# A change to a kernel

A Trainium2 kernel in Tile for eight cores. Each change is traced through the code before it is run; then its result is given, and at the end why.

## The inputs

From the reference program:

~~~python
D_MODEL = 1024
BATCH = 1
SEQ = 512
DEPTH = 1
ATTN_HEADS = 8
HEAD_DIM = 64
ATTN_WIDTH = ATTN_HEADS * HEAD_DIM
LRU_WIDTH = D_MODEL - ATTN_WIDTH
LRU_BLOCKS = 8
LRU_BLOCK_DIM = LRU_WIDTH // LRU_BLOCKS
MIX_WIDTH = ATTN_WIDTH + LRU_WIDTH
IN_WIDTH = 4 * ATTN_WIDTH + 2 * LRU_WIDTH
MOBA_BLOCK = 256
MOBA_TOPK = 3
QUERY_CHUNK = 8
CONV_WIDTH = 4
LRU_C = 8.0
ROPE_THETA = 10000.0
EPS = 1e-6
kernel_name = "hymba_moba_rglru_block"
_drawn_inputs = setup_float32
def setup_float32(seed: int = 0) -> dict:
    key = jax.random.key(0)
    ks = jax.random.split(key, 20)
    f32 = jnp.float32
    nrm = lambda k, shape, s: jax.random.normal(k, shape, f32) * s
    u = jax.random.uniform(ks[13], (DEPTH, LRU_WIDTH), f32, 0.9, 0.999)
    a0 = u ** (1.0 / LRU_C)
    lru_lambda = jnp.log(a0) - jnp.log1p(-a0)
    return {
        "x": nrm(ks[0], (BATCH, SEQ, D_MODEL), 1.0),
        "c": nrm(ks[1], (BATCH, D_MODEL), 1.0),
        "w_mod": nrm(ks[2], (DEPTH, D_MODEL, 3 * D_MODEL), 0.5 * D_MODEL ** -0.5),
        "b_mod": nrm(ks[3], (DEPTH, 3 * D_MODEL), 0.01),
        "norm_gain": 1.0 + nrm(ks[4], (DEPTH, D_MODEL), 0.02),
        "w_in": nrm(ks[5], (DEPTH, D_MODEL, IN_WIDTH), D_MODEL ** -0.5),
        "conv_w": nrm(ks[6], (DEPTH, CONV_WIDTH, LRU_WIDTH), CONV_WIDTH ** -0.5),
        "conv_b": nrm(ks[7], (DEPTH, LRU_WIDTH), 0.01),
        "w_rgate": nrm(ks[8], (DEPTH, LRU_BLOCKS, LRU_BLOCK_DIM, LRU_BLOCK_DIM), LRU_BLOCK_DIM ** -0.5),
        "b_rgate": nrm(ks[9], (DEPTH, LRU_BLOCKS, LRU_BLOCK_DIM), 0.01),
        "w_igate": nrm(ks[10], (DEPTH, LRU_BLOCKS, LRU_BLOCK_DIM, LRU_BLOCK_DIM), LRU_BLOCK_DIM ** -0.5),
        "b_igate": nrm(ks[11], (DEPTH, LRU_BLOCKS, LRU_BLOCK_DIM), 0.01),
        "lru_lambda": lru_lambda,
        "attn_out_gain": 1.0 + nrm(ks[14], (DEPTH, ATTN_WIDTH), 0.02),
        "lru_out_gain": 1.0 + nrm(ks[15], (DEPTH, LRU_WIDTH), 0.02),
        "w_out": nrm(ks[16], (DEPTH, MIX_WIDTH, D_MODEL), MIX_WIDTH ** -0.5),
        "final_gain": 1.0 + nrm(ks[17], (D_MODEL,), 0.02),
    }
def setup_float32(seed=0):
    import zlib
    import numpy as np
    out = dict(_drawn_inputs(seed))
    spreads = {}
    factors = {'b_mod': 6.109,
     'norm_gain': 8.0,
     'conv_b': 8.0,
     'w_rgate': 2.699,
     'b_rgate': 64.0,
     'b_igate': 64.0,
     'attn_out_gain': 34.192,
     'lru_out_gain': 32.214,
     'final_gain': 8.583}
    for name, (base, spread) in spreads.items():
        noise = np.random.default_rng([zlib.crc32(name.encode()), seed]).standard_normal(out[name].shape)
        drawn = base * np.exp(spread * noise) if base else spread * noise
        out[name] = __import__('jax').numpy.asarray(drawn.astype(out[name].dtype))
    for name, factor in factors.items():
        out[name] = (out[name] * factor).astype(out[name].dtype)
    return out
def setup_inputs():
    return {k: jnp.asarray(v).astype(jnp.bfloat16) for k, v in setup_float32(0).items()}
~~~

## The kernel

This version passes the check below.

~~~python
import math
import numpy as np
from concourse import mybir, bass
from concourse.libnrt import PhysicalAddress, logical_to_physical_core_id
from concourse.replica_groups import get_dma_mask_from_physical
F = mybir.dt.float32
B = mybir.dt.bfloat16
H = mybir.dt.float16
A = mybir.AluOpType
AF = mybir.ActivationFunctionType
AX = mybir.AxisListType
ET = mybir.EngineType
ALL = ("core_a", "core_b", "hbm")
GROUPS = [list(range(8))]
def input_shard_spec():
    return {
        "conv_w": (None, None, ALL),
        "conv_b": (None, ALL),
        "w_rgate": (None, ALL, None, None),
        "b_rgate": (None, ALL, None),
        "w_igate": (None, ALL, None, None),
        "b_igate": (None, ALL, None),
        "lru_lambda": (None, ALL),
        "attn_out_gain": (None, ALL),
        "lru_out_gain": (None, ALL),
    }
def rope_table():
    pos = np.arange(512, dtype=np.float32)
    inv = 10000.0 ** (-np.arange(0, 64, 2, dtype=np.float32) / 64)
    ang = (pos[:, None] * inv[None, :].astype(np.float32)).T
    c, s = np.cos(ang), np.sin(ang)
    t = np.stack([np.concatenate([c, c, c, c]), np.concatenate([s, -s, s, -s])], 1)
    return np.ascontiguousarray(t.reshape(128, 1024)).astype(np.float16)
def kernel(tc, ins, outs):
    nc = tc.nc
    v, s, g, t, sp = nc.vector, nc.scalar, nc.gpsimd, nc.tensor, nc.sync
    out = outs[0]
    with (
        tc.sbuf_pool(name="sb", bufs=1) as pool,
        tc.tile_pool(name="ps", bufs=8, space=bass.MemoryType.PSUM) as pp,
        tc.manual_schedule(engines={ET.PE, ET.Activation, ET.DVE, ET.Pool, ET.SP}),
    ):
        def T(name, shape, dt):
            return pool.tile(shape, dt, name=name)
        def P(name, shape, dt=F):
            return pp.tile(shape, dt, name=name, tag="b")
        x = [T(f"x{j}", [128, 1024], B) for j in range(4)]
        sm = T("sm", [32, 128], B)
        prm = T("prm", [8, 64], B)
        prm2 = T("prm2", [2, 64], B)
        bg = T("bg", [8, 128], B)
        wm = T("wm", [128, 8, 256], B)
        wg1 = T("wxv", [128, 8, 2, 64], B)
        wg2 = T("wqk", [128, 8, 2, 64], B)
        wg3 = T("wzz", [128, 8, 2, 64], B)
        rope = T("rope", [128, 2, 512], H)
        rt = nc.inline_tensor(rope_table())
        wmg = T("wmg", [128, 8, 128], B)
        wgb = T("wgb", [128, 2, 128], B)
        xres = T("xres", [128, 2, 256], B)
        fgb = T("fgb", [128, 256], B)
        wo = T("wo", [128, 8, 1024], B)
        mod = T("mod", [128, 2], F)
        def wload(w, i, grp):
            sp.dma_start(
                out=w[:, :, i, :],
                in_=ins["w_in"][0, :, bass.ds(pid * 64 + grp * 512, 64)].rearrange("(k p) c -> p k c", p=128),
            )
        pid = sp.partition_id()
        def xload(e, j):
            e.dma_start(out=x[j][:], in_=ins["x"][0, j * 128:(j + 1) * 128, :])
        xload(s, 0)
        s.dma_start(out=sm[0:8, :], in_=ins["c"][0].rearrange("(k p) -> k p", p=128))
        xload(s, 1)
        xload(sp, 2)
        s.preload_act_table_set("natural_log_exp_and_others")
        sp.dma_start(out=wm[:], in_=ins["w_mod"][0, :, bass.ds(pid * 256, 256)].rearrange("(k p) c -> p k c", p=128))
        xload(sp, 3)
        wload(wg1, 0, 4)
        wload(wg1, 1, 2)
        sp.dma_start(out=prm[0:4, :], in_=ins["conv_w"][0])
        sp.dma_start(out=prm[4:5, :], in_=ins["conv_b"][:, :])
        sp.dma_start(out=prm[5:6, :], in_=ins["b_rgate"][0])
        sp.dma_start(out=prm[6:7, :], in_=ins["b_igate"][0])
        sp.dma_start(out=prm[7:8, :], in_=ins["lru_lambda"][:, :])
        big = [T(f"big{q}", [128, 8, 256], B) for q in range(2)]
        ones = T("ones", [128, 512], B)
        ident = T("ident", [128, 128], B)
        identh = T("identh", [128, 128], H)
        perm = T("perm", [128, 128], H)
        maskq = T("maskq", [128, 128], B)
        maskk = T("maskk", [128, 128], B)
        zer = T("zer", [128, 128], B)
        istk = T("istk", [128, 64], H)
        half2 = T("half2", [128, 2], B)
        onesf = T("onesf", [32, 64], F)
        mixs = [T(f"mixs{q}", [128, 8, 18], F) for q in range(2)]
        pair = T("pair", [128, 128], F)
        eps = T("eps", [128, 1], F)
        one1 = T("one1", [128, 1], F)
        lnh = T("lnh", [128, 1], F)
        tiny = T("tiny", [128, 1], F)
        mhalf = T("mhalf", [128, 1], F)
        v1 = T("v1", [128, 4, 128], B)
        xl = T("xl", [64, 515], B)
        NEG = -1.0e30
        v.memset(ones[:], 1.0)
        v.memset(zer[:], 0.0)
        g.affine_select(ident[:], ones[:, 0:128], [[-1, 128]], A.is_equal, 0.0, base=0, channel_multiplier=1)
        g.dma_start(out=sm[8:16, :], in_=ins["norm_gain"][0].rearrange("(k p) -> k p", p=128))
        g.dma_start(out=sm[16:32, :], in_=ins["b_mod"][0, 0:2048].rearrange("(k p) -> k p", p=128))
        v.memset(mhalf[:], -0.5)
        v.memset(eps[:], 1e-6)
        v.memset(one1[:], 1.0)
        v.memset(tiny[:], 1e-24)
        v.memset(lnh[:], math.log(0.5))
        v.memset(wgb[:], 0.0)
        v.memset(xl[:, 0:3], 0.0)
        v.memset(v1[:, :, 64:128], 1.0)
        qT = T("qT", [128, 512], H)
        kT = T("kT", [128, 512], H)
        v.memset(qT[64:128, :], 0.0)
        v.memset(kT[64:128, :], 0.0)
        v.memset(half2[:], 0.0)
        v.memset(half2[0:64, 0:1], 1.0)
        v.memset(half2[64:128, 1:2], 1.0)
        v.memset(onesf[:], 1.0)
        v.tensor_copy(identh[:], ident[:])
        pv = perm[:].rearrange("p (a b c) -> p a b c", a=2, b=2)
        iv = ident[:].rearrange("p (a b c) -> p a b c", a=2, b=2)
        for b in range(2):
            v.tensor_copy(pv[:, :, b, :], iv[:, :, 1 - b, :])
        v.tensor_tensor(istk[:], ident[:, 0:64], ident[:, 64:128], A.add)
        v.tensor_tensor(pair[:].rearrange("p (a b) -> p a b", a=4), istk[:, None, 0:32].to_broadcast([128, 4, 32]),
                        istk[:, None, 32:64].to_broadcast([128, 4, 32]), A.add)
        g.affine_select(maskq[:], zer[:], [[-1, 128]], A.is_ge, NEG, base=0, channel_multiplier=1)
        g.affine_select(maskk[:], zer[:], [[1, 128]], A.is_ge, NEG, base=0, channel_multiplier=-1)
        def warm(n, w=128):
            p = P("warm", [128, w])
            for _ in range(n):
                t.matmul(p[:], ones[:, 0:128], ones[:, 0:w], start=True, stop=True)
        xT = T("xT", [128, 8, 512], H)
        hT = T("hT", [128, 8, 512], H)
        ssA = T("ssA", [128, 4], F)
        ssB = T("ssB", [128, 4], F)
        ssx = T("ssx", [128, 4], F)
        rstd = T("rstd", [128, 4], F)
        junkA = T("junkA", [128, 512], B)
        junkB = T("junkB", [128, 512], B)
        tps, dgs = {}, {}
        cf = T("cf", [128, 8], F)
        ce = T("ce", [128, 8], F)
        cd1 = T("cd1", [128, 8], F)
        cr = T("cr", [128, 8], F)
        cact = T("cact", [128, 8], H)
        smt = T("smt", [128, 32], F)
        pm = T("pm", [128, 8], F)
        def sq(j):
            c = slice(j, j + 1)
            s.activation(junkA[:], x[j][:, 0:512], AF.Square, accum_out=ssA[:, c])
            v.scalar_tensor_tensor(junkB[:], x[j][:, 512:1024], 1.0, x[j][:, 512:1024], A.mult, A.mult, accum_out=ssB[:, c])
        def ss(j):
            c = slice(j, j + 1)
            v.tensor_scalar(ssx[:, c], ssA[:, c], ssB[:, c], 1024e-6, A.add, A.add)
            g.tensor_tensor(rstd[:, c], ssx[:, c], mhalf[:], A.pow)
        def dg(j):
            dgs[j] = T(f"dg{j}", [128, 128], H)
            v.tensor_scalar(dgs[j][:], ident[:], rstd[:, j:j + 1], 32.0, A.mult, A.mult)
        def xt(j):
            for h in range(2):
                tps[j, h] = P(f"xp{j}{h}", [128, 4, 128])
                for k in range(4):
                    kk = h * 4 + k
                    t.matmul(tps[j, h][:, k, :], x[j][:, kk * 128:(kk + 1) * 128], dgs[j][:], start=(k == 0), stop=(k == 3), skip_group_check=True)
        def xe(j, h, e):
            (e.copy if e is s else e.tensor_copy)(xT[:, 4 * h:4 * h + 4, j * 128:(j + 1) * 128], tps[j, h][:])
        modx = T("modx", [128, 8, 2], F)
        mod_exchange = tc.collective(replica_groups=GROUPS, shared_outs=[modx[:]], sems=1, stream="mod")
        mcc = mod_exchange.__enter__()
        def gate_rows(i, h):
            g.dma_start(out=wgb[h * 64:(h + 1) * 64, i, h * 64:(h + 1) * 64], in_=ins[("w_rgate", "w_igate")[i]][0, 0])
        cT_p = P("cT", [128, 8], B)
        gate_rows(0, 0)
        gate_rows(0, 1)
        warm(18)
        t.transpose(cT_p[:], sm[0:8, :], ident[0:8, 0:8])
        smt_p = P("smtp", [128, 32], B)
        warm(12)
        sq(0)
        v.tensor_scalar(cf[:], cT_p[:], -80.0, None, A.max)
        s.activation(ce[:], cf[:], AF.Exp, scale=-1.0)
        ss(0)
        sq(1)
        v.tensor_scalar(cd1[:], ce[:], 1.0, None, A.add)
        dg(0)
        gate_rows(1, 0)
        xt(0)
        warm(6)
        ss(1)
        v.reciprocal(cr[:], cd1[:])
        sq(2)
        v.tensor_tensor(cact[:], cf[:], cr[:], A.mult)
        dg(1)
        gate_rows(1, 1)
        xt(1)
        warm(3)
        v.memset(prm2[0:1, 0:1], 0.0)
        xe(0, 0, s)
        xe(0, 1, s)
        ss(2)
        mod_p = P("modp", [128, 2])
        for m in range(2):
            for k in range(8):
                t.matmul(mod_p[:, m:m + 1], wm[:, k, m * 128:(m + 1) * 128], cact[:, k:k + 1], start=(k == 0), stop=(k == 7), skip_group_check=True)
        v.tensor_copy(mod[:], mod_p[:])
        mcc.remote_dma_broadcast_einops(modx[:], mod[:], remote_sem=mcc.sems[0], repeat="R p f -> S p R f")
        mcc.wait_inc(mcc.sems[0], 16, acquire=[modx[:]])
        mod_exchange.__exit__(None, None, None)
        t.transpose(smt_p[:], sm[:], ident[0:32, 0:32])
        dg(2)
        xt(2)
        warm(8)
        v.tensor_copy(smt[:], smt_p[:])
        xe(1, 0, s)
        sq(3)
        xe(1, 1, s)
        ss(3)
        pm_p = P("pmp", [128, 8])
        cd = T("cd", [64, 4, 64], B)
        sp.dma_start(out=prm2[0:1, :], in_=ins["attn_out_gain"][:, :])
        wload(wg2, 0, 0)
        wload(wg2, 1, 1)
        sp.dma_start(out=rope[:].rearrange("p b c -> p (b c)"), in_=rt[:])
        wload(wg3, 0, 3)
        wload(wg3, 1, 5)
        sp.dma_start(out=prm2[1:2, :], in_=ins["lru_out_gain"][:, :])
        sp.dma_start(out=bg[:], in_=ins["b_mod"][0, 2048:3072].rearrange("(k p) -> k p", p=128))
        sp.dma_start(out=wmg[:], in_=ins["w_mod"][0, :, bass.ds(pid * 128 + 2048, 128)].rearrange("(k p) c -> p k c", p=128))
        for r in range(0, 8, 2):
            for h in range(2):
                sp.dma_start(
                    out=wo[h * 64:(h + 1) * 64, r:r + 2, :],
                    in_=ins["w_out"][0, h * 512 + r * 64:h * 512 + (r + 2) * 64, :].rearrange("(r p) c -> p r c", p=64),
                )
        for w in range(4):
            for q in range(2):
                sp.dma_start(out=xres[w * 32:(w + 1) * 32, q, :], in_=ins["x"][0, bass.ds(pid * 32 + q * 256, 32), w * 256:(w + 1) * 256])
            sp.dma_start(out=fgb[w * 32:(w + 1) * 32, :], in_=ins["final_gain"][None, w * 256:(w + 1) * 256].to_broadcast([32, 256]))
        lam = pm[:, 7:8]
        lab = T("lab", [128, 1], F)
        lex = T("lex", [128, 1], F)
        lln = T("lln", [128, 1], F)
        lmx = T("lmx", [128, 1], F)
        spl = T("spl", [128, 1], F)
        c4 = T("c4", [128, 1], F)
        hb = T("hb", [128, 2], F)
        g5 = T("g5", [128, 1], F)
        mm = T("mm", [128, 16], F)
        G = T("G", [128, 8], F)
        halves = [slice(0, 256), slice(256, 512)]
        v.tensor_tensor(mm[:], modx[:].rearrange("p r f -> p (r f)"), smt[:, 16:32], A.add)
        v.scalar_tensor_tensor(G[:], mm[:, 8:16], 1.0, smt[:, 8:16], A.add, A.mult)
        def modulate(e, ks, eng):
            for k in ks:
                if eng is s:
                    s.activation(hT[:, k, halves[e]], xT[:, k, halves[e]], AF.Identity, scale=G[:, k:k + 1], bias=mm[:, k:k + 1])
                else:
                    eng.tensor_scalar(hT[:, k, halves[e]], xT[:, k, halves[e]], G[:, k:k + 1], mm[:, k:k + 1], A.mult, A.add)
        banks = {}
        for name, shape, dt in (
            ("xv0", [128, 256], F), ("qk0", [128, 256], F), ("xv1", [128, 256], F), ("qk1", [128, 256], F),
            ("cp", [128, 256], F), ("gnp", [128, 2], F), ("qrp0", [64, 256], F), ("krp0", [128, 256], F),
            ("zz", [128, 512], F), ("gp0", [128, 256], F), ("gp1", [128, 256], F), ("S1", [128, 256], F),
            ("S0", [128, 128], F), ("vtp", [128, 4, 64], B), ("qrp1", [64, 256], F), ("krp1", [128, 256], F),
            ("OT1", [128, 256], F), ("ST1", [128, 2, 128], F), ("ST0", [128, 1, 128], F), ("S3", [128, 512], F),
            ("S2", [128, 384], F), ("ST3", [128, 4, 128], F), ("ST2", [128, 3, 128], F), ("gtp", [128, 1], F),
            ("bcp1", [128, 32], F), ("OT0", [128, 256], F), ("ssp0", [32, 8, 2], F), ("bgT", [128, 8], B),
            ("gbp", [128, 2, 128], F), ("wrm", [128, 512], F), ("bcp0", [128, 32], F), ("Y0", [128, 256], F),
            ("fp0", [128, 1], F), ("ssp1", [32, 8, 2], F), ("Y1", [128, 256], F), ("fp1", [128, 1], F),
        ):
            banks[name] = P(name, shape, dt)
        def proj(p, w, ks=range(8), c=slice(0, 512)):
            wf = w[:].rearrange("p k a b -> p k (a b)")
            for k in ks:
                t.matmul(p[:], wf[:, k, :], hT[:, k, c], start=(k == 0), stop=(k == 7))
        def keep(n, w=512):
            for _ in range(n):
                t.matmul(banks["wrm"][:, 0:w], ones[:, 0:128], ones[:, 0:w], start=True, stop=True)
        lo, hi = slice(0, 64), slice(64, 128)
        mA = [T(f"mA{e}", [128, 256], H) for e in range(2)]
        mB = [T(f"mB{e}", [128, 256], H) for e in range(2)]
        th = T("th", [128, 2, 256], F)
        L = T("L", [128, 256], F)
        aa = T("aa", [128, 256], F)
        a2 = T("a2", [128, 256], F)
        tt = T("tt", [128, 256], F)
        gx = T("gx", [128, 256], B)
        ww = T("ww", [128, 256], F)
        vT = T("vT", [64, 512], B)
        xc = T("xc", [128, 256], B)
        gsb = T("gsb", [128, 1], F)
        gx8 = T("gx8", [128, 8, 1], F)
        thz = T("thz", [128, 512], F)
        sz = [T(f"sz{e}", [128, 256], B) for e in range(2)]
        lw = T("lw", [128, 256], F)
        nn = T("nn", [128, 256], B)
        u = T("u", [128, 256], B)
        ah = [T(f"ah{e}", [128, 256], F) for e in range(2)]
        rec = [T(f"rec{e}", [64, 256], F) for e in range(2)]
        lrc = [T(f"lrc{e}", [64, 256], F) for e in range(2)]
        sqm = [T(f"sqm{e}", [128, 256], B) for e in range(2)]
        mrs = [T(f"mrs{e}", [128, 8, 18], F) for e in range(2)]
        PTs, Ds = {}, {}
        def ropev(e):
            v.tensor_tensor(mA[e][:], banks[f"qk{e}"][:], rope[:, 0, halves[e]], A.mult)
            v.tensor_tensor(mB[e][:], banks[f"qk{e}"][:], rope[:, 1, halves[e]], A.mult)
        def ropep(e):
            qp, kp = banks[f"qrp{e}"], banks[f"krp{e}"]
            for i, (a, b) in enumerate(((identh, mA[e]), (perm, mB[e]))):
                t.matmul(qp[:], a[:, 0:64], b[:], start=(i == 0), stop=(i == 1), skip_group_check=True)
                t.matmul(kp[64:128, :], a[:, 64:128], b[:], start=(i == 0), stop=(i == 1), skip_group_check=True)
        def ropee(e):
            s.copy(qT[0:64, halves[e]], banks[f"qrp{e}"][:])
            v.tensor_copy(kT[0:64, halves[e]], banks[f"krp{e}"][64:128, :])
        def smm(j):
            n = (j + 1) * 128
            S = banks[f"S{j}"]
            t.matmul(S[:], qT[:, j * 128:n], kT[:, 0:n], start=True, stop=False)
            t.matmul(S[:, j * 128:n], ident[:], maskq[:], start=False, stop=True)
        def dmx(j, e):
            mx = T(f"mx{j}", [128, 1], F)
            v.reduce_max(mx[:], banks[f"S{j}"][:], AX.X)
            Ds[j] = T(f"D{j}", [128, 128], B)
            e.tensor_scalar(Ds[j][:], ident[:], mx[:], -1.0, A.mult, A.mult)
        def stmm(j):
            n = (j + 1) * 128
            ST = banks[f"ST{j}"]
            for i in range(j + 1):
                t.matmul(ST[:, i, :], kT[:, i * 128:(i + 1) * 128], qT[:, j * 128:n], start=(i == 0), stop=False, skip_group_check=True)
            t.matmul(ST[:, j, :], ident[:], maskk[:], start=False, stop=False, skip_group_check=True)
        def stm(j):
            t.matmul(banks[f"ST{j}"][:], ones[:, 0:128], Ds[j][:, None, :].to_broadcast([128, j + 1, 128]), start=False, stop=True, skip_group_check=True)
        def ex(j):
            PTs[j] = T(f"PT{j}", [128, j + 1, 128], B)
            s.activation(PTs[j][:], banks[f"ST{j}"][:], AF.Exp, scale=0.125)
        def omm(j):
            c = slice((j % 2) * 128, (j % 2) * 128 + 128)
            for i in range(j + 1):
                t.matmul(banks[f"OT{j // 2}"][:, c], v1[:, i, :], PTs[j][:, i, :], start=(i == 0), stop=(i == j), skip_group_check=True)
        def lnl(e):
            s.activation(lrc[e][:], banks[f"OT{e}"][64:128, :], AF.Ln)
        def recl(e):
            s.activation(rec[e][:], lrc[e][:], AF.Exp, scale=-1.0)
        def norml(e):
            v.tensor_tensor(ah[e][lo, :], banks[f"OT{e}"][0:64, :], rec[e][:], A.mult)
        def mixed(e):
            v.scalar_tensor_tensor(mixs[e][:].bitcast(B)[:, :, 0:32], ah[e][:].rearrange("p (a b) -> p a b", a=8), g5[:],
                                   sz[e][:].rearrange("p (a b) -> p a b", a=8), A.mult, A.mult)
        def square(e):
            s.activation(sqm[e][:], ah[e][:], AF.Square)
        def scan(e):
            p = slice(e * 64, e * 64 + 64)
            v.tensor_tensor_scan(ah[e][hi, :], aa[p, :], u[p, :], 0.0 if e == 0 else ah[0][hi, 255:256], A.mult, A.add)
        def stat(e):
            for d in range(8):
                t.matmul(banks[f"ssp{e}"][:, d, :], sqm[e][:, d * 32:(d + 1) * 32], half2[:], start=True, stop=True, skip_group_check=True)
        modulate(0, (3, 6), g)
        modulate(0, (0, 1), v)
        dg(3)
        xt(3)
        warm(2)
        xe(2, 0, s)
        xe(2, 1, s)
        modulate(0, (2, 4, 5, 7), v)
        proj(banks["xv0"], wg1, c=halves[0])
        for h in range(2):
            t.matmul(pm_p[h * 64:(h + 1) * 64, :], prm[:], ident[0:8, 0:8], start=True, stop=True, skip_group_check=True)
        xe(3, 0, s)
        xe(3, 1, v)
        s.copy(xl[:, 3:259], banks["xv0"][0:64, :])
        modulate(1, (3, 6), g)
        modulate(1, (2, 5), s)
        modulate(1, (0, 1), v)
        v.tensor_copy(pm[:], pm_p[:])
        v.scalar_tensor_tensor(lab[:], lam, -1.0, lam, A.mult, A.max)
        modulate(1, (4, 7), v)
        s.activation(lex[:], lab[:], AF.Exp, scale=-1.0)
        s.activation(lln[:], lex[:], AF.Ln, bias=one1[:])
        s.preload_act_table_set("exp_and_others")
        for k in range(4):
            g.tensor_scalar(cd[:, k, :], ident[0:64, 0:64], pm[0:64, k:k + 1], None, A.mult)
        for q in range(2):
            g.memset(mixs[q][:, :, 16:18], 0.0)
        g.memset(big[0][:], 0.0)
        proj(banks["qk0"], wg2, c=halves[0])
        proj(banks["xv1"], wg1, c=halves[1])
        s.copy(xl[:, 259:515], banks["xv1"][0:64, :])
        ropev(0)
        ropep(0)
        proj(banks["qk1"], wg2, c=halves[1])
        ropee(0)
        v.tensor_scalar(lmx[:], lam, -1.0, 0.0, A.mult, A.max)
        v.tensor_tensor(spl[:], lln[:], lmx[:], A.add)
        v.tensor_scalar(c4[:], spl[:], 4.0, None, A.mult)
        v.tensor_scalar(hb[:], pm[:, 5:7], 0.5, None, A.mult)
        cp = banks["cp"]
        for k in range(4):
            for h in range(2):
                t.matmul(cp[h * 64:(h + 1) * 64, :], cd[:, k, :], xl[:, k + 256 * h:k + 256 * h + 256], start=(k == 0), stop=(k == 3), skip_group_check=True)
        gn_p = banks["gnp"]
        for h in range(2):
            t.matmul(gn_p[h * 64:(h + 1) * 64, :], prm2[:], ident[0:2, 0:2], start=True, stop=True, skip_group_check=True)
        s.copy(vT[:, 0:256], banks["xv0"][64:128, :])
        s.copy(vT[:, 256:512], banks["xv1"][64:128, :])
        ropev(1)
        s.activation(xc[:], cp[:], AF.Identity, bias=pm[:, 4:5])
        smm(1)
        smm(0)
        ropep(1)
        gp = [banks["gp0"], banks["gp1"]]
        for i in range(2):
            t.matmul(gp[i][:], wgb[:, i, :], xc[:], start=True, stop=True)
        proj(banks["zz"], wg3, range(0, 2))
        ropee(1)
        s.activation(th[:, 0, :], gp[0][:], AF.Tanh, scale=0.5, bias=hb[:, 0:1])
        s.activation(th[:, 1, :], gp[1][:], AF.Tanh, scale=0.5, bias=hb[:, 1:2])
        dmx(1, v)
        v.tensor_scalar(L[:], th[:, 0, :], 1.0, c4[:], A.add, A.mult)
        dmx(0, v)
        g.memset(big[1][:], 0.0)
        s.activation(tt[:], L[:], AF.Tanh)
        s.activation(a2[:], L[:], AF.Exp, scale=-2.0)
        s.activation(aa[:], L[:], AF.Exp, scale=-1.0)
        proj(banks["zz"], wg3, range(2, 5))
        stmm(1)
        stm(1)
        stmm(0)
        stm(0)
        ex(1)
        ex(0)
        proj(banks["zz"], wg3, range(5, 8))
        s.activation(thz[:], banks["zz"][:], AF.Tanh, scale=0.5)
        s.preload_act_table_set("natural_log_exp_and_others")
        smm(3)
        smm(2)
        vt_p = banks["vtp"]
        for j in range(4):
            t.transpose(vt_p[:, j, :], vT[:, j * 128:(j + 1) * 128], ident[0:64, 0:64])
        stmm(3)
        stmm(2)
        for h in range(2):
            v.tensor_scalar(g5[h * 64:(h + 1) * 64, :], gn_p[h * 64:(h + 1) * 64, h:h + 1], 0.5, None, A.mult)
        v.scalar_tensor_tensor(gx[:], th[:, 1, :], 1.0, xc[:], A.add, A.mult)
        v.scalar_tensor_tensor(ww[:], a2[:], 1.0, tt[:], A.add, A.mult)
        dmx(3, v)
        v.tensor_copy(v1[:, :, 0:64], vt_p[:])
        dmx(2, v)
        for k in range(8):
            t.matmul(banks["gtp"][:], wmg[:, k, :], cact[:, k:k + 1], start=(k == 0), stop=(k == 7))
        stm(3)
        omm(1)
        omm(0)
        stm(2)
        s.activation(lw[:], ww[:], AF.Ln, bias=tiny[:])
        ex(3)
        s.activation(nn[:], lw[:], AF.Exp, scale=0.5, bias=lnh[:])
        ex(2)
        lnl(0)
        recl(0)
        v.scalar_tensor_tensor(sz[0][:], thz[:, 0:256], 1.0, banks["zz"][:, 0:256], A.add, A.mult)
        v.tensor_copy(gsb[:], banks["gtp"][:])
        v.scalar_tensor_tensor(sz[1][:], thz[:, 256:512], 1.0, banks["zz"][:, 256:512], A.add, A.mult)
        v.tensor_tensor(u[:], nn[:], gx[:], A.mult)
        cc = tc.collective(replica_groups=GROUPS, shared_outs=[gx8[:], mrs[0][:], mrs[1][:]], sems=3, stream="mix")
        mc = cc.__enter__()
        mc.remote_dma_broadcast_einops(gx8[:], gsb[:], remote_sem=mc.sems[0], repeat="R p f -> S p R f")
        mc.wait_inc(mc.sems[0], 16, acquire=[gx8[:]])
        scan(0)
        t.transpose(banks["bgT"][:], bg[:], ident[0:8, 0:8])
        gcol = T("gcol", [128, 8], H)
        gbc = T("gbc", [128, 256], H)
        omm(3)
        omm(2)
        keep(3)
        norml(0)
        scan(1)
        v.tensor_tensor(gcol[:], gx8[:, :, 0], banks["bgT"][:], A.add)
        for q in range(2):
            for w in range(4):
                t.matmul(banks["gbp"][w * 32:(w + 1) * 32, q, :], gcol[:, w * 2 + q:w * 2 + q + 1].to_broadcast([128, 32]), identh[:], start=(q == 0), stop=(q == 1), skip_group_check=True)
        lnl(1)
        square(0)
        recl(1)
        mixed(0)
        stat(0)
        norml(1)
        v.tensor_copy(mixs[0][0:32, :, 16:18], banks["ssp0"][:])
        mc.remote_dma_broadcast_einops(mrs[0][:], mixs[0][:], remote_sem=mc.sems[1], rearrange="R p S f -> S p R f")
        keep(2)
        square(1)
        s.copy(gbc[:].rearrange("p (a b) -> p a b", a=2), banks["gbp"][:])
        mixed(1)
        stat(1)
        v.tensor_copy(mixs[1][0:32, :, 16:18], banks["ssp1"][:])
        mc.remote_dma_broadcast_einops(mrs[1][:], mixs[1][:], remote_sem=mc.sems[2], rearrange="R p S f -> S p R f")
        mc.wait_inc(mc.sems[1], 16, acquire=[mrs[0][:]])
        mc.wait_inc(mc.sems[2], 16, acquire=[mrs[1][:]])
        cc.__exit__(None, None, None)
        st = [T(f"st{q}", [32, 2], F) for q in range(2)]
        rs = [T(f"rs{q}", [32, 2], F) for q in range(2)]
        D2 = [T(f"E{q}", [32, 2, 32], F) for q in range(2)]
        bc = [T(f"bc{q}", [128, 32], H) for q in range(2)]
        ms = [T(f"ms{q}", [128, 8, 32], B) for q in range(2)]
        z1 = [T(f"z1{q}", [128, 256], F) for q in range(2)]
        z2 = [T(f"z2{q}", [128, 256], F) for q in range(2)]
        zf = [T(f"zf{q}", [128, 256], F) for q in range(2)]
        o = [T(f"o{q}", [128, 256], B) for q in range(2)]
        fss = [T(f"fss{q}", [128, 1], F) for q in range(2)]
        fr = [T(f"fr{q}", [128, 1], F) for q in range(2)]
        fr2 = [T(f"fr2{q}", [128, 1], F) for q in range(2)]
        def scale_rows(q):
            v.tensor_reduce(st[q][:], mrs[q][0:32, :, 16:18].rearrange("p r f -> p f r"), AX.X, A.add)
            s.activation(rs[q][:], st[q][:], AF.Ln, scale=1.0 / 512, bias=eps[0:32, :])
            v.tensor_tensor(D2[q][:], istk[0:32, None, 0:32].to_broadcast([32, 2, 32]), rs[q][:, :, None].to_broadcast([32, 2, 32]), A.mult)
        def spread(q):
            for h in range(2):
                t.matmul(banks[f"bcp{q}"][h * 64:(h + 1) * 64, :], onesf[:], D2[q][:, h, :], start=True, stop=True, skip_group_check=True)
            s.activation(bc[q][:], banks[f"bcp{q}"][:], AF.Exp, scale=-0.5)
        def scaled(q):
            v.tensor_tensor(ms[q][:], mrs[q][:].bitcast(B)[:, :, 0:32], bc[q][:, None, :].to_broadcast([128, 8, 32]), A.mult)
        def outproj(q, rr):
            for r in rr:
                for w in range(4):
                    t.matmul(banks[f"Y{q}"][w * 32:(w + 1) * 32, :], ms[q][:, r, :], wo[:, r, w * 256:(w + 1) * 256], start=(r == 0), stop=(r == 7), skip_group_check=True)
        def gated(q):
            v.tensor_tensor(z1[q][:], banks[f"Y{q}"][:], gbc[:], A.mult)
        def resid(q):
            v.tensor_tensor(z2[q][:], z1[q][:], xres[:, q, :], A.add)
        def gained(q):
            v.tensor_tensor(zf[q][:], z2[q][:], fgb[:], A.mult)
        def final(q):
            s.activation(junkA[:, 0:256], z2[q][:], AF.Square, accum_out=fss[q][:])
            t.matmul(banks[f"fp{q}"][:], pair[:], fss[q][:], start=True, stop=True)
            s.activation(fr[q][:], banks[f"fp{q}"][:], AF.Ln, scale=1.0 / 1024, bias=eps[:])
            s.activation(fr2[q][:], fr[q][:], AF.Exp, scale=-0.5)
        scale_rows(0)
        keep(2)
        spread(0)
        scaled(0)
        keep(1)
        scale_rows(1)
        outproj(0, range(0, 4))
        spread(1)
        outproj(0, range(4, 8))
        scaled(1)
        gated(0)
        outproj(1, range(8))
        resid(0)
        gained(0)
        final(0)
        gated(1)
        resid(1)
        v.tensor_scalar(o[0][:], zf[0][:], fr2[0][:], None, A.mult)
        gained(1)
        final(1)
        v.tensor_scalar(o[1][:], zf[1][:], fr2[1][:], None, A.mult)
        with tc.collective(replica_groups=GROUPS, shared_outs=[big[0][:], big[1][:]], sems=2, stream="out") as cc:
            for arm in tc.SwitchCoreId([ET.Pool], n=128):
                rank = arm.logical % 8
                base = arm.logical - rank
                phys = [logical_to_physical_core_id(base + r, arm.node_id_4) for r in range(8)]
                root = PhysicalAddress.from_phys(phys[0], node_id=arm.node_id_4)
                masks = [get_dma_mask_from_physical(p, phys[0]) for p in phys]
                for q in range(2):
                    cc.remote_dma(big[q][:, rank, :], o[q][:], remote_sem=cc.sems[q], pid=root.pnc, routing_id=root.rid, dma_engine_mask=masks[rank])
                if rank == 0:
                    total = sum(bin(m).count("1") for m in masks)
                    for q in range(2):
                        cc.wait_inc(cc.sems[q], total, acquire=[big[q][:]])
        ov = out[0].rearrange("(q r t) (w c) -> q w t r c", r=8, q=2, w=4)
        for q in range(2):
            for w in range(4):
                (sp if w % 2 == 0 else s).dma_start(out=ov[q, w], in_=big[q][w * 32:(w + 1) * 32])
~~~

## The check

Each version is built for the chip and then run in the instruction-level simulator with its race detector on. The run must end, and the outputs must be finite and agree with the reference within bounds. A version can fail by a data race, a semaphore race, a deadlock, NaN or inf, wrong values, a read of memory that it has not written, or a refusal by the build. The simulator fills memory that was never written with NaN and refuses most reads of bytes that still belong to an earlier tile. Tile gives a tile its slot at its first write; tiles of one tag take their slots in the order in which the code first writes them, while other ready work may be reordered; a deadlock over slots is found when the kernel is built.

## Change 1, to the kernel above

~~~diff
--- before.py
+++ after.py
@@ -46,8 +46,9 @@
             return pp.tile(shape, dt, name=name, tag="b")
         x = [T(f"x{j}", [128, 1024], B) for j in range(4)]
         sm = T("sm", [32, 128], B)
-        prm = T("prm", [8, 64], B)
+        prm = T("prm", [7, 64], B)
         prm2 = T("prm2", [2, 64], B)
+        lamr = T("lamr", [1, 64], B)
         bg = T("bg", [8, 128], B)
         wm = T("wm", [128, 8, 256], B)
         wg1 = T("wxv", [128, 8, 2, 64], B)
@@ -73,16 +74,12 @@
         s.dma_start(out=sm[0:8, :], in_=ins["c"][0].rearrange("(k p) -> k p", p=128))
         xload(s, 1)
         xload(sp, 2)
+        sp.dma_start(out=lamr[:], in_=ins["lru_lambda"][:, :])
         s.preload_act_table_set("natural_log_exp_and_others")
         sp.dma_start(out=wm[:], in_=ins["w_mod"][0, :, bass.ds(pid * 256, 256)].rearrange("(k p) c -> p k c", p=128))
         xload(sp, 3)
         wload(wg1, 0, 4)
         wload(wg1, 1, 2)
-        sp.dma_start(out=prm[0:4, :], in_=ins["conv_w"][0])
-        sp.dma_start(out=prm[4:5, :], in_=ins["conv_b"][:, :])
-        sp.dma_start(out=prm[5:6, :], in_=ins["b_rgate"][0])
-        sp.dma_start(out=prm[6:7, :], in_=ins["b_igate"][0])
-        sp.dma_start(out=prm[7:8, :], in_=ins["lru_lambda"][:, :])
         big = [T(f"big{q}", [128, 8, 256], B) for q in range(2)]
         ones = T("ones", [128, 512], B)
         ident = T("ident", [128, 128], B)
@@ -154,7 +151,7 @@
         cr = T("cr", [128, 8], F)
         cact = T("cact", [128, 8], H)
         smt = T("smt", [128, 32], F)
-        pm = T("pm", [128, 8], F)
+        pm = T("pm", [128, 7], F)
         def sq(j):
             c = slice(j, j + 1)
             s.activation(junkA[:], x[j][:, 0:512], AF.Square, accum_out=ssA[:, c])
@@ -179,6 +176,16 @@
         mcc = mod_exchange.__enter__()
         def gate_rows(i, h):
             g.dma_start(out=wgb[h * 64:(h + 1) * 64, i, h * 64:(h + 1) * 64], in_=ins[("w_rgate", "w_igate")[i]][0, 0])
+        lam_p = P("lamp", [128, 1])
+        lam = T("lam", [128, 1], F)
+        lab = T("lab", [128, 1], F)
+        lex = T("lex", [128, 1], F)
+        lln = T("lln", [128, 1], F)
+        lmx = T("lmx", [128, 1], F)
+        spl = T("spl", [128, 1], F)
+        c4 = T("c4", [128, 1], F)
+        hb = T("hb", [128, 2], F)
+        g5 = T("g5", [128, 1], F)
         cT_p = P("cT", [128, 8], B)
         gate_rows(0, 0)
         gate_rows(0, 1)
@@ -194,16 +201,21 @@
         v.tensor_scalar(cd1[:], ce[:], 1.0, None, A.add)
         dg(0)
         gate_rows(1, 0)
+        for h in range(2):
+            t.matmul(lam_p[h * 64:(h + 1) * 64, :], lamr[:], ident[0:1, 0:1], start=True, stop=True, skip_group_check=True)
         xt(0)
         warm(6)
         ss(1)
         v.reciprocal(cr[:], cd1[:])
+        v.tensor_copy(lam[:], lam_p[:])
+        v.tensor_tensor(cact[:], cf[:], cr[:], A.mult)
+        v.scalar_tensor_tensor(lab[:], lam[:], -1.0, lam[:], A.mult, A.max)
+        v.tensor_scalar(lmx[:], lam[:], -1.0, 0.0, A.mult, A.max)
         sq(2)
-        v.tensor_tensor(cact[:], cf[:], cr[:], A.mult)
+        s.activation(lex[:], lab[:], AF.Exp, scale=-1.0)
+        s.activation(lln[:], lex[:], AF.Ln, bias=one1[:])
         dg(1)
         gate_rows(1, 1)
-        xt(1)
-        warm(3)
         v.memset(prm2[0:1, 0:1], 0.0)
         xe(0, 0, s)
         xe(0, 1, s)
@@ -212,25 +224,31 @@
         for m in range(2):
             for k in range(8):
                 t.matmul(mod_p[:, m:m + 1], wm[:, k, m * 128:(m + 1) * 128], cact[:, k:k + 1], start=(k == 0), stop=(k == 7), skip_group_check=True)
+        xt(1)
+        t.transpose(smt_p[:], sm[:], ident[0:32, 0:32])
+        warm(6)
         v.tensor_copy(mod[:], mod_p[:])
         mcc.remote_dma_broadcast_einops(modx[:], mod[:], remote_sem=mcc.sems[0], repeat="R p f -> S p R f")
-        mcc.wait_inc(mcc.sems[0], 16, acquire=[modx[:]])
-        mod_exchange.__exit__(None, None, None)
-        t.transpose(smt_p[:], sm[:], ident[0:32, 0:32])
         dg(2)
         xt(2)
         warm(8)
+        sq(3)
         v.tensor_copy(smt[:], smt_p[:])
         xe(1, 0, s)
-        sq(3)
         xe(1, 1, s)
         ss(3)
-        pm_p = P("pmp", [128, 8])
+        mcc.wait_inc(mcc.sems[0], 16, acquire=[modx[:]])
+        mod_exchange.__exit__(None, None, None)
+        pm_p = P("pmp", [128, 7])
         cd = T("cd", [64, 4, 64], B)
         sp.dma_start(out=prm2[0:1, :], in_=ins["attn_out_gain"][:, :])
         wload(wg2, 0, 0)
         wload(wg2, 1, 1)
         sp.dma_start(out=rope[:].rearrange("p b c -> p (b c)"), in_=rt[:])
+        sp.dma_start(out=prm[0:4, :], in_=ins["conv_w"][0])
+        sp.dma_start(out=prm[4:5, :], in_=ins["conv_b"][:, :])
+        sp.dma_start(out=prm[5:6, :], in_=ins["b_rgate"][0])
+        sp.dma_start(out=prm[6:7, :], in_=ins["b_igate"][0])
         wload(wg3, 0, 3)
         wload(wg3, 1, 5)
         sp.dma_start(out=prm2[1:2, :], in_=ins["lru_out_gain"][:, :])
@@ -246,15 +264,6 @@
             for q in range(2):
                 sp.dma_start(out=xres[w * 32:(w + 1) * 32, q, :], in_=ins["x"][0, bass.ds(pid * 32 + q * 256, 32), w * 256:(w + 1) * 256])
             sp.dma_start(out=fgb[w * 32:(w + 1) * 32, :], in_=ins["final_gain"][None, w * 256:(w + 1) * 256].to_broadcast([32, 256]))
-        lam = pm[:, 7:8]
-        lab = T("lab", [128, 1], F)
-        lex = T("lex", [128, 1], F)
-        lln = T("lln", [128, 1], F)
-        lmx = T("lmx", [128, 1], F)
-        spl = T("spl", [128, 1], F)
-        c4 = T("c4", [128, 1], F)
-        hb = T("hb", [128, 2], F)
-        g5 = T("g5", [128, 1], F)
         mm = T("mm", [128, 16], F)
         G = T("G", [128, 8], F)
         halves = [slice(0, 256), slice(256, 512)]
@@ -302,6 +311,7 @@
         gx8 = T("gx8", [128, 8, 1], F)
         thz = T("thz", [128, 512], F)
         sz = [T(f"sz{e}", [128, 256], B) for e in range(2)]
+        szg = T("szg", [128, 256], B)
         lw = T("lw", [128, 256], F)
         nn = T("nn", [128, 256], B)
         u = T("u", [128, 256], B)
@@ -367,42 +377,37 @@
         modulate(0, (3, 6), g)
         modulate(0, (0, 1), v)
         dg(3)
+        proj(banks["xv0"], wg1, range(0, 4), c=halves[0])
         xt(3)
-        warm(2)
         xe(2, 0, s)
         xe(2, 1, s)
         modulate(0, (2, 4, 5, 7), v)
-        proj(banks["xv0"], wg1, c=halves[0])
-        for h in range(2):
-            t.matmul(pm_p[h * 64:(h + 1) * 64, :], prm[:], ident[0:8, 0:8], start=True, stop=True, skip_group_check=True)
+        proj(banks["xv0"], wg1, range(4, 8), c=halves[0])
         xe(3, 0, s)
-        xe(3, 1, v)
-        s.copy(xl[:, 3:259], banks["xv0"][0:64, :])
+        xe(3, 1, s)
         modulate(1, (3, 6), g)
         modulate(1, (2, 5), s)
-        modulate(1, (0, 1), v)
+        modulate(1, (0, 1, 4, 7), v)
+        s.copy(xl[:, 3:259], banks["xv0"][0:64, :])
+        s.preload_act_table_set("exp_and_others")
+        proj(banks["qk0"], wg2, c=halves[0])
+        for h in range(2):
+            t.matmul(pm_p[h * 64:(h + 1) * 64, :], prm[:], ident[0:7, 0:7], start=True, stop=True, skip_group_check=True)
         v.tensor_copy(pm[:], pm_p[:])
-        v.scalar_tensor_tensor(lab[:], lam, -1.0, lam, A.mult, A.max)
-        modulate(1, (4, 7), v)
-        s.activation(lex[:], lab[:], AF.Exp, scale=-1.0)
-        s.activation(lln[:], lex[:], AF.Ln, bias=one1[:])
-        s.preload_act_table_set("exp_and_others")
+        v.tensor_tensor(spl[:], lln[:], lmx[:], A.add)
+        v.tensor_scalar(c4[:], spl[:], 4.0, None, A.mult)
+        v.tensor_scalar(hb[:], pm[:, 5:7], 0.5, None, A.mult)
         for k in range(4):
             g.tensor_scalar(cd[:, k, :], ident[0:64, 0:64], pm[0:64, k:k + 1], None, A.mult)
         for q in range(2):
             g.memset(mixs[q][:, :, 16:18], 0.0)
         g.memset(big[0][:], 0.0)
-        proj(banks["qk0"], wg2, c=halves[0])
         proj(banks["xv1"], wg1, c=halves[1])
         s.copy(xl[:, 259:515], banks["xv1"][0:64, :])
         ropev(0)
         ropep(0)
         proj(banks["qk1"], wg2, c=halves[1])
         ropee(0)
-        v.tensor_scalar(lmx[:], lam, -1.0, 0.0, A.mult, A.max)
-        v.tensor_tensor(spl[:], lln[:], lmx[:], A.add)
-        v.tensor_scalar(c4[:], spl[:], 4.0, None, A.mult)
-        v.tensor_scalar(hb[:], pm[:, 5:7], 0.5, None, A.mult)
         cp = banks["cp"]
         for k in range(4):
             for h in range(2):
@@ -474,6 +479,7 @@
         cc = tc.collective(replica_groups=GROUPS, shared_outs=[gx8[:], mrs[0][:], mrs[1][:]], sems=3, stream="mix")
         mc = cc.__enter__()
         mc.remote_dma_broadcast_einops(gx8[:], gsb[:], remote_sem=mc.sems[0], repeat="R p f -> S p R f")
+        g.tensor_scalar(szg[:], sz[0][:], g5[:], None, A.mult)
         mc.wait_inc(mc.sems[0], 16, acquire=[gx8[:]])
         scan(0)
         t.transpose(banks["bgT"][:], bg[:], ident[0:8, 0:8])
@@ -481,27 +487,28 @@
         gbc = T("gbc", [128, 256], H)
         omm(3)
         omm(2)
-        keep(3)
         norml(0)
         scan(1)
+        lnl(1)
+        recl(1)
+        square(0)
+        keep(4)
+        stat(0)
+        norml(1)
+        g.tensor_tensor(mixs[0][:].bitcast(B)[:, :, 0:32], ah[0][:].rearrange("p (a b) -> p a b", a=8),
+                        szg[:].rearrange("p (a b) -> p a b", a=8), A.mult)
+        v.tensor_copy(mixs[0][0:32, :, 16:18], banks["ssp0"][:])
+        mc.remote_dma_broadcast_einops(mrs[0][:], mixs[0][:], remote_sem=mc.sems[1], rearrange="R p S f -> S p R f")
+        square(1)
+        mixed(1)
         v.tensor_tensor(gcol[:], gx8[:, :, 0], banks["bgT"][:], A.add)
+        keep(1)
+        stat(1)
+        v.tensor_copy(mixs[1][0:32, :, 16:18], banks["ssp1"][:])
         for q in range(2):
             for w in range(4):
                 t.matmul(banks["gbp"][w * 32:(w + 1) * 32, q, :], gcol[:, w * 2 + q:w * 2 + q + 1].to_broadcast([128, 32]), identh[:], start=(q == 0), stop=(q == 1), skip_group_check=True)
-        lnl(1)
-        square(0)
-        recl(1)
-        mixed(0)
-        stat(0)
-        norml(1)
-        v.tensor_copy(mixs[0][0:32, :, 16:18], banks["ssp0"][:])
-        mc.remote_dma_broadcast_einops(mrs[0][:], mixs[0][:], remote_sem=mc.sems[1], rearrange="R p S f -> S p R f")
-        keep(2)
-        square(1)
         s.copy(gbc[:].rearrange("p (a b) -> p a b", a=2), banks["gbp"][:])
-        mixed(1)
-        stat(1)
-        v.tensor_copy(mixs[1][0:32, :, 16:18], banks["ssp1"][:])
         mc.remote_dma_broadcast_einops(mrs[1][:], mixs[1][:], remote_sem=mc.sems[2], rearrange="R p S f -> S p R f")
         mc.wait_inc(mc.sems[1], 16, acquire=[mrs[0][:]])
         mc.wait_inc(mc.sems[2], 16, acquire=[mrs[1][:]])
~~~

### Trace

**Step 1. The hunks in order.**
- `prm` shrinks to 7 rows, `lamr` [1,64] bf16 is new.
- A DMA into `lamr` is added on SP. The five `prm` loads leave the head of the queue; the four that remain sit after `rope`.
- `pm` becomes [128,7].
- `lam_p` (PSUM, tag "b") and `lam`…`g5` are created earlier.
- Two `lam_p` matmuls come before `xt(0)`, and `lam`, `lab`, `lmx`, `lex`, `lln` move up.
- `xt(1)` and the `smt_p` transpose follow the `mod_p` matmuls. The `sems[0]` wait and the exit go after `ss(3)`.
- `pm_p` becomes [128,7].
- `szg` [128,256] bf16 is new.
- The `xv0` projection is split into `range(0, 4)` and `range(4, 8)`. `modulate(1, …)`, `qk0`, the `pm_p` matmuls, `spl`, `c4`, `hb` and the table preload move.
- `g.tensor_scalar(szg…)` is added.
- The tail is reordered: `mixed(0)` becomes a Pool `tensor_tensor`, and the `keep` counts and `gbp` move.

**Step 2. The lambda path.** Who fills `lamr`? `sp.dma_start(out=lamr[:], in_=ins["lru_lambda"][:, :])` carries 1×64 after sharding, which matches the tile. The matmul takes `lamr[:]` with K=1, M=64 and `ident[0:1, 0:1]` with N=1. For h=0 it writes partitions 0–63 of `lam_p`, for h=1 partitions 64–127. These are different quadrants of one bank, so the Trainium skill's zero region in "PSUM — Partial Sum Buffer" keeps the two `start=True` groups apart. `v.tensor_copy(lam[:], lam_p[:])` reads all 128 written rows. `lab` is max(-lam, lam), `lmx` is max(-lam, 0), and both operands are in SBUF. `lex` and `lln` use Exp and Ln while `natural_log_exp_and_others` is the active set, and `one1` was memset earlier. These values are all written before `spl` adds `lln` and `lmx`.

**Step 3. `prm` with seven rows.** Rows 0–3, 4, 5 and 6 are loaded before the `pm_p` matmuls in code order. `prm[:]` is [7,64] and `ident[0:7, 0:7]` matches K=7, N=7. Later uses are `pm[:, 4:5]`, `pm[:, 5:7]` and `pm[0:64, k:k + 1]` for k=0..3, and nothing names column 7 now. The indices stay inside the tile.

**Step 4. PSUM slots, eight for tag "b".** In the head, `cT_p` is read by `cf` before `lam_p` is first written. Then come `lam_p`, `xp00`, `xp01` and a warm tile, four live. After `xe(0, …)`: `mod_p`, `xp10`, `xp11`, `smt_p` and a warm tile, five. `xt(2)` adds two and another warm tile; `mod_p` has been read by then. Then `xv0`, `xp20`, `xp21`, `xp30`, `xp31` are five.

Middle: `xv0`, `qk0`, `pm_p`, `xv1`, `qrp0`, `krp0`, `qk1` are seven at most. At the first `zz` matmul the live ones are `gnp`, `S1`, `S0`, `qrp1`, `krp1`, `gp0`, `gp1` and `zz`, which is eight; no ninth is first written before the reads in `ropee(1)`.

Tail: `OT1`, `bgT`, `wrm`, `ssp0`, then `ssp1` and `gbp`; well under eight. No first write waits on a reader that comes after it in code order.

**Step 5. The moved wait on the mod exchange.** Could the wait now depend on something behind it? The send follows `v.tensor_copy(mod[:], mod_p[:])`, and `mod_p` needs `cact` and `wm`, neither of which needs `modx`. Between send and wait stand `dg(2)`, `xt(2)`, `sq(3)`, `xe(1, …)` and `ss(3)`; none reads `modx`. The first reader, the `mm` add, comes after `mcc.wait_inc(mcc.sems[0], 16, acquire=[modx[:]])`. That line closes it.

**Step 6. The split `xv0` projection.** Does every `hT` slice that the first part reads have a writer ahead of it? The new order is:

`modulate(0, (3, 6), g)`
`modulate(0, (0, 1), v)`
`dg(3)`
`proj(banks["xv0"], wg1, range(0, 4), c=halves[0])`
`xt(3)`, `xe(2, 0, s)`, `xe(2, 1, s)`
`modulate(0, (2, 4, 5, 7), v)`
`proj(banks["xv0"], wg1, range(4, 8), c=halves[0])`

`proj` runs `t.matmul(p[:], wf[:, k, :], hT[:, k, c], …)` for k in its range, with columns 0–255:
- k=0: `hT[:, 0, 0:256]` was written by Vector.
- k=1: `hT[:, 1, 0:256]` was written by Vector.
- k=2: the writers so far are k=3 and 6 (Pool) and k=0 and 1 (Vector). Slice 2 has none; its only half-0 writer is `modulate(0, (2, 4, 5, 7), v)`, later in the code.
- k=3: written by Pool.

In the second part, k=4, 5, 7 and 6 all have writers ahead.

**Step 7. Can anything rescue k=2?** `hT` is made once, `T("hT", [128, 8, 512], H)`, in a pool with `bufs=1`, and no memset names it. Nothing before this point writes `hT` except `modulate`. The dependencies are recorded in code order, so the matmul at k=2 reads first and the later Vector write is a write after read, held behind it. Waiting cannot turn it into the right order: the matmul always takes 256 columns on 128 partitions that nobody has written. The previous order had the whole projection after `modulate(0, (2, 4, 5, 7), v)`, so the split is what opened this. The bytes are the simulator's NaN fill, and they would go into `xv0`, then `xl` and `vT`.

**Step 8. The remaining places.** Half 1 is complete before `xv1`: (3, 6), (2, 5) and (0, 1, 4, 7) are all eight slices. `qk0` follows all of half 0. The `exp_and_others` preload comes after `lln`, and the next Ln is after the set is changed back.

`g.tensor_scalar(szg…)` takes SBUF operands only, `sz[0]` and `g5`, both written above, so the rule that GpSimd has no PSUM access is kept. The Pool `tensor_tensor` reads `ah[0]`, whose low half is from `norml(0)` and high half from `scan(0)`, and `szg`; it writes `mixs[0]` before the send. `square(0)` follows both writers of `ah[0]`, `stat(0)` follows `square(0)`, and `stat(1)` follows `square(1)`. `gcol` reads `gx8` after its wait and `bgT` after its transpose, and `gbp` follows `gcol`.

**Step 9. Forecast.** One fault stands: the k=2 matmul of the first `xv0` part reads `hT[:, 2, 0:256]` before its only writer. It is certain on every schedule and early in the run. Since the fill is NaN, a report of NaN is the second possibility, but the cause is the read of unwritten memory, and that is met first. No build refusal, slot cycle or semaphore fault was found ahead of it.

Verdict before the run: it reads memory that it has not written, or goes out of bounds (chance of passing: 3 in 100).

### Result

The version read memory that it had not written, or went out of bounds.

~~~text
concourse.bass_interp.WorkerFailure: Worker process crashed during simulation: 1 (exit code 1), 2 (exit code 1), 3 (exit code 1), 4 (exit code 1), 5 (exit code 1), 6 (exit code 1), 8 (exit code 1)
Worker 1 raised RuntimeError: Attempt to read data for sbuf tensor hT_190 (id: 51) accessed memory that's uninitialized
(The other workers' errors are in this exception's `raised`, and on stderr.)
~~~

## Trying a fix

Steps 6 and 7 found it: the uninitialized sbuf tensor `hT_190` (id 51) in Worker 1's message is `hT`, whose half-0 slice 2 the k=2 matmul reads first. The first part may take only slices 0, 1, 3 and 6.

~~~diff
--- before.py
+++ after.py
@@ -378,10 +378,10 @@
         modulate(0, (0, 1), v)
         dg(3)
-        proj(banks["xv0"], wg1, range(0, 4), c=halves[0])
+        proj(banks["xv0"], wg1, (0, 1, 3, 6), c=halves[0])
         xt(3)
         xe(2, 0, s)
         xe(2, 1, s)
         modulate(0, (2, 4, 5, 7), v)
-        proj(banks["xv0"], wg1, range(4, 8), c=halves[0])
+        proj(banks["xv0"], wg1, (2, 4, 5, 7), c=halves[0])
         xe(3, 0, s)
         xe(3, 1, s)
~~~

The first part now reads only slices written by Pool (3, 6) and Vector (0, 1); the second reads exactly what Vector writes just before it. Together they cover all eight once, with `start` still at k=0, the first matmul, and `stop` at k=7, the last. The bank order is unchanged, so no slot risk is added. What remains is a fault that the early stop hid, in the reordered tail or the exchanges; none is visible. Chance of passing: 90 in 100.

The patched version passed the check.

The run confirms that with slices 0, 1, 3 and 6 in the first part and 2, 4, 5 and 7 in the second, every read of `hT` has an earlier writer; the patched version was not run on a chip. The patch cures the fault and adds no order beyond the data. Four matmuls still stand ahead of `xt(3)`, so no part of the change is given up. Another place to mend is the Vector call, which could write slice 2 earlier.

## Why change 1 failed

The deciding rule is that every slice a matmul reads needs a writer earlier in the code, since Tile orders a later write behind the read; it rests on the code and the message. Before the change the whole `xv0` projection followed all eight half-0 writes.

The values on a chip would suffer too (not run): the matmul would take whatever bytes lie in `hT` slice 2 and add their products into `xv0`, hence into `xl` and `vT`.

The trace in hindsight. Step 6 decided it, by matching each k of the first part with its writer, and step 7 showed that no dependency could rescue slice 2. Both hold. The result settles step 9's doubt: the simulator refused the read itself, so NaN did not surface first. The PSUM counts of step 4, the moved exchange wait of step 5 and the tail of step 8 drew no complaint in the patched version, which keeps all three. No step rested on left-out lines. The trace named no second fault, and the run showed none.

To carry over. When a loop over slices is split and its first part moved ahead of some producers, list for each index of that part the line that writes it, and check that the line stands earlier in the code; Tile orders a later write behind the read.
